# A change to a kernel

A Trainium2 kernel in Tile. Each change is traced through the code before it is run; then its result is given, and at the end why.

## The inputs

From the reference program:

~~~python
D_MODEL = 1024
BATCH = 1
SEQ = 512
DEPTH = 2
N_MIXERS = 2
EPS = 1e-6
LRU_WIDTH = 1280
LRU_BLOCKS = 10
LRU_BLOCK_W = LRU_WIDTH // LRU_BLOCKS
LRU_CONV = 4
LRU_C = 8.0
N_HEADS = 16
HEAD_DIM = 64
N_KV = 4
GROUP = N_HEADS // N_KV
N_BRANCH = 3
CMP_BLOCK = 32
CMP_STRIDE = 16
CMP_HIDDEN = 256
SEL_BLOCK = 64
N_SELECT = 8
WINDOW = 512
Q_BLOCK = 64
FORCED_BONUS = 1e4
NEG = -1e30
Q_COLS = N_HEADS * HEAD_DIM
KV_COLS = 2 * N_KV * HEAD_DIM
NSA_IN = Q_COLS + N_BRANCH * KV_COLS + N_BRANCH * N_HEADS
D_FF = 3072
FFN_CONV = 3
kernel_name = "hybrid_rglru_nsa_convffn"
_drawn_inputs = setup_inputs
def setup_inputs(seed: int = 0) -> dict:
    key = jax.random.key(seed)
    ks = iter(jax.random.split(key, 32))
    n_a = len(range(0, DEPTH, N_MIXERS))
    n_b = len(range(1, DEPTH, N_MIXERS))
    def nrm(shape, scale):
        return jax.random.normal(next(ks), shape, jnp.float32) * scale
    def gain(shape):
        return 1.0 + nrm(shape, 0.05)
    x = nrm((BATCH, SEQ, D_MODEL), 1.0)
    lru_norm_g = gain((n_a, D_MODEL))
    lru_w_in = nrm((n_a, D_MODEL, 2 * LRU_WIDTH), D_MODEL ** -0.5)
    lru_conv_w = nrm((n_a, LRU_CONV, LRU_WIDTH), LRU_CONV ** -0.5)
    lru_conv_b = nrm((n_a, LRU_WIDTH), 0.02)
    lru_gate_w = nrm((n_a, 2, LRU_BLOCKS, LRU_BLOCK_W, LRU_BLOCK_W), LRU_BLOCK_W ** -0.5)
    lru_gate_b = nrm((n_a, 2, LRU_WIDTH), 0.1)
    a_c = jax.random.uniform(next(ks), (n_a, LRU_WIDTH), jnp.float32, 0.9, 0.999)
    s = a_c ** (1.0 / LRU_C)
    lru_a_param = jnp.log(s) - jnp.log1p(-s)
    lru_w_out = nrm((n_a, LRU_WIDTH, D_MODEL), LRU_WIDTH ** -0.5)
    nsa_norm_g = gain((n_b, D_MODEL))
    nsa_w_in = nrm((n_b, D_MODEL, NSA_IN), D_MODEL ** -0.5)
    nsa_cmp_pos = nrm((n_b, 2, CMP_BLOCK, HEAD_DIM), 0.1)
    nsa_cmp_w1 = nrm((n_b, 2, CMP_BLOCK * HEAD_DIM, CMP_HIDDEN), (CMP_BLOCK * HEAD_DIM) ** -0.5)
    nsa_cmp_b1 = nrm((n_b, 2, CMP_HIDDEN), 0.02)
    nsa_cmp_w2 = nrm((n_b, 2, CMP_HIDDEN, HEAD_DIM), CMP_HIDDEN ** -0.5)
    nsa_w_out = nrm((n_b, Q_COLS, D_MODEL), Q_COLS ** -0.5)
    ffn_norm_g = gain((DEPTH, D_MODEL))
    ffn_w_in = nrm((DEPTH, D_MODEL, 2 * D_FF), D_MODEL ** -0.5)
    ffn_conv_w = nrm((DEPTH, FFN_CONV, D_FF), FFN_CONV ** -0.5)
    ffn_conv_b = nrm((DEPTH, D_FF), 0.02)
    ffn_w_out = nrm((DEPTH, D_FF, D_MODEL), D_FF ** -0.5)
    final_norm_g = gain((D_MODEL,))
    return {"x": x, "lru_norm_g": lru_norm_g, "lru_w_in": lru_w_in, "lru_conv_w": lru_conv_w,
            "lru_conv_b": lru_conv_b, "lru_gate_w": lru_gate_w, "lru_gate_b": lru_gate_b,
            "lru_a_param": lru_a_param, "lru_w_out": lru_w_out, "nsa_norm_g": nsa_norm_g,
            "nsa_w_in": nsa_w_in, "nsa_cmp_pos": nsa_cmp_pos, "nsa_cmp_w1": nsa_cmp_w1,
            "nsa_cmp_b1": nsa_cmp_b1, "nsa_cmp_w2": nsa_cmp_w2, "nsa_w_out": nsa_w_out,
            "ffn_norm_g": ffn_norm_g, "ffn_w_in": ffn_w_in, "ffn_conv_w": ffn_conv_w,
            "ffn_conv_b": ffn_conv_b, "ffn_w_out": ffn_w_out, "final_norm_g": final_norm_g}
def setup_inputs(seed=0):
    import zlib
    import numpy as np
    out = dict(_drawn_inputs(seed))
    spreads = {}
    factors = {'lru_gate_b': 3.014, 'nsa_norm_g': 2.73, 'nsa_cmp_b1': 8.0, 'ffn_conv_b': 3.863}
    for name, (base, spread) in spreads.items():
        noise = np.random.default_rng([zlib.crc32(name.encode()), seed]).standard_normal(out[name].shape)
        drawn = base * np.exp(spread * noise) if base else spread * noise
        out[name] = __import__('jax').numpy.asarray(drawn.astype(out[name].dtype))
    for name, factor in factors.items():
        out[name] = (out[name] * factor).astype(out[name].dtype)
    return out
~~~

## The kernel

This version passes the check below. Parts that the changes do not touch are left out, as marked.

~~~python
from contextlib import ExitStack
import numpy as np
import concourse.bass as bass
import concourse.bacc as bacc
import concourse.tile as tile
from concourse import mybir
from concourse.bass_utils import run_bass_kernel_spmd
F32 = mybir.dt.float32
F32R = mybir.dt.float32r
AF = mybir.ActivationFunctionType
ALU = mybir.AluOpType
AX = mybir.AxisListType
NEG = -1e30
NT = 512
KD = 8
NB = 10
NF = 24
DMA = 3
NP = 10
ORD = (3, 0, 2, 1)
BASE = 10
HP = 100
KA, DEF = 8, 5
FILL = ((-.1, .2), (.2, .5), (.66, .8), (.8, 1.), (1., 1.18), (1.18, 1.36), (1.36, 1.54), (1.68, 1.8),
        (1.8, 2.), (2., 2.25), (2.66, 2.8)) + ((2.3, 2.45), (2.45, 2.6)) + tuple(
            (2.8 + .19 * m, 2.99 + .19 * m) for m in range(6))
SLOPE = [2.0 ** (-0.5 * (h + 1)) for h in range(16)]
P_LRUG, P_NSAG, P_FFNG, P_FING = 0, 8, 16, 32
P_CW, P_CB, P_GB, P_AP = 40, 80, 90, 110
P_FW, P_FB = 120, 264
P_B1, P_POS = 312, 316
P_END = 380
C_ID, C_D, C_DC, C_SC, C_ROW, C_ONE, C_SL = 0, 128, 640, 768, 776, 777, 778
C_END = 794
def constants():
    c = np.zeros((128, C_END), np.float32)
    p = np.arange(128)[:, None]
    c[:, C_ID:C_ID + 128] = np.eye(128)
    d = np.arange(512)[None] - 384 - p
    c[:, C_D:C_D + 512] = np.where(d <= 0, d, NEG)
    for i in range(4):
        t = 128 * i + p
        j = np.arange(32)[None]
        dd = np.where((16 * j + 31 <= t) & (j < 31), 16 * j + 15.5 - t, NEG)
        c[:, C_DC + 32 * i:C_DC + 32 * i + 32] = dd
# ... lines 46 to 48 left out
    c[:, C_ROW] = np.arange(128) >= 31
    c[:, C_ONE] = 1.0
    c[:, C_SL:C_SL + 16] = SLOPE
    return c
class Trunk:
    def __init__(self, ctx, tc, a, stages):
        self.ctx, self.tc, self.a, self.stages = ctx, tc, a, stages
        self.nc = tc.nc
        nc = self.nc
        self.T, self.V, self.S, self.G = nc.tensor, nc.vector, nc.scalar, nc.gpsimd
        ep = lambda **k: ctx.enter_context(tc.tile_pool(**k))
        self.cp = ep(name="cp", bufs=1)
        self.wp = ep(name="wp", bufs=2)
        self.np_ = ep(name="np", bufs=2)
    def plan(self):
        a, w = self.a, []
        nsa = (0, 0)
        if "lru" in self.stages:
            gw = lambda n: (a["lru_gate"][n], 256, True)
            for n in range(NB):
                w.append((a["lru_in"][n], 1024, True))
                w.append((a["lru_in"][NB + n], 1024, True))
                if n > 0:
                    w.append(gw(n - 1))
            oa = [(a["lru_oa"][m], 128 * KA, True) for m in range(KD)]
            ob = [(a["lru_ob"][m], 128 * (NB - KA), True) for m in range(KD)]
            w += [gw(NB - 1)] + oa[:DEF] + ob[:DEF]
            for m in range(DEF, KD):
                w += [oa[m], ob[m]]
        for l in range(2):
            if l == 1 and "nsa" in self.stages:
                n0 = len(w)
                w += self.nsa_plan()
                nsa = (n0, len(w) + DMA)
            if f"ffn{l}" in self.stages:
                for f in range(NF):
                    w.append((a["ffn_in"][l, f], 1024, True))
                    w.append((a["ffn_in"][l, NF + f], 1024, True))
                for m in range(KD):
                    for c in range(3):
                        w.append((a["ffn_out"][l, m, c], 1024, True))
        self.ws, self.wi, self.wd, self.wsp = w, 0, 0, 0
        self.wraw, self.wt = {}, {}
        self.wx_in = lambda i: not nsa[0] <= i < nsa[1]
        self.spl = 2
    def wtile(self, i, dt, name):
        if i % 3 == 2 and self.wx_in(i):
            return self.wx.tile([128, 1024], dt, name=name + "x")
        return self.wp.tile([128, 1024], dt, name=name)
    def _dma(self, i):
        src, n, sp = self.ws[i]
        raw = self.wtile(i, F32, "wraw")
        self.nc.sync.dma_start(raw[:, :n], src)
        self.wraw[i] = raw
    def _split(self, i):
        src, n, sp = self.ws[i]
        raw = self.wraw.pop(i)
        hi = self.wtile(i, F32R, "whi")
        lo = self.wtile(i, F32R, "wlo")
        self.S.activation(hi[:, :n], raw[:, :n], AF.Copy)
        self.V.tensor_sub(lo[:, :n], raw[:, :n], hi[:, :n].bitcast(F32))
        self.wt[i] = (hi, lo)
    def w(self):
        i = self.wi
        self.wi += 1
        while self.wd < min(i + DMA, len(self.ws)):
            self._dma(self.wd)
            self.wd += 1
        while self.wsp < min(i + 1 + self.spl, len(self.ws)):
            with self.tc.high_priority(offset=HP):
                self._split(self.wsp)
            self.wsp += 1
        return self.wt.pop(i)
    def mm3(self, ps, wh, wl, xh, xl, first, last):
        mm = self.T.matmul
        mm(ps, wh, xh, start=first, stop=False)
        mm(ps, wh, xl, start=False, stop=False)
        mm(ps, wl, xh, start=False, stop=last)
    def proj(self, ps, w, xs, ks, nk=KD, M=128, off=0):
        hi, lo = w
        for j, k in enumerate(ks):
            xh, xl = xs[k]
            sl = slice(j * M, (j + 1) * M)
            self.mm3(ps, hi[:, sl], lo[:, sl], xh, xl, k == 0, k == nk - 1)
    def tact(self, out, in_, func, **k):
        ins = self.S.activation(out, in_, func, **k)
        ins = getattr(ins, "ins", ins)
        grp = {AF.Tanh: AF.Sigmoid}.get(func, func)
        if grp == self.tgrp:
            deps = [] if self.manual else self.tins[:1]
        else:
            deps, self.tins, self.tgrp = self.tins, [], grp
        for d in deps:
            self.tc.add_manual_dep(ins, d, mybir.DependencyInfo(
                mybir.DependencyClass.NoSync, mybir.DependencyReason.DATA), reason="table order")
        self.tins.append(ins.name)
    def norm_begin(self, gcol):
        self.gcol = gcol
        self.ssum = self.np_.tile([128, NT], F32, name="ssum", bufs=1)
        self.xs = [None] * KD
    def norm_add(self, k, split=True):
        if split:
            self.norm_split(k)
        self.norm_sq(k)
    def norm_split(self, k):
        x = self.x[k]
        g = self.prm[:, self.gcol + k:self.gcol + k + 1]
        xh = self.cp.tile([128, NT], F32R, name=f"xh{k}")
        xl = self.cp.tile([128, NT], F32R, name=f"xl{k}")
        self.S.activation(xh, x, AF.Copy, scale=g)
        self.V.scalar_tensor_tensor(xl, x, g, xh.bitcast(F32), op0=ALU.mult, op1=ALU.subtract)
        self.xs[k] = (xh, xl)
    def norm_sq(self, k):
        x = self.x[k]
        if k == 0:
            self.S.activation(self.ssum, x, AF.Square)
        else:
            sq = self.np_.tile([128, NT], F32, name="sq")
            self.S.activation(sq, x, AF.Square)
            self.V.tensor_add(self.ssum, self.ssum, sq)
    def norm_finish(self, newps):
        T, V = self.T, self.V
        for k in self.sqpend:
            self.norm_sq(k)
        self.sqpend = []
        ps = newps()
        for t in range(4):
            T.matmul(ps[:, t:t + 1], self.ssum[:, 128 * t:128 * t + 128],
                     self.cst[:, C_ONE:C_ONE + 1], start=True, stop=True)
        v = self.np_.tile([128, 4], F32, name="nv", bufs=1)
        V.tensor_scalar(v, ps[:, :4], 1.0 / 1024.0, 1e-6, op0=ALU.mult, op1=ALU.add)
        self.rtok = self.np_.tile([128, 4], F32, name="rtok", bufs=1)
        self.G.tensor_tensor(self.rtok, v, self.mhalf, op=ALU.pow)
    def norm_spread(self, newps):
        T = self.T
        ps = newps()
        for t in range(4):
            T.matmul(ps[:, 128 * t:128 * t + 128], self.rtok[:, t:t + 1].to_broadcast([128, 128]),
                     self.ident, start=True, stop=True)
        self.rbc = self.np_.tile([128, NT], F32, name="rbc", bufs=1)
        self.S.activation(self.rbc, ps, AF.Copy)
    def start(self):
        nc, a = self.nc, self.a
        self.prm = self.cp.tile([128, P_END], F32, name="prm")
        self.cst = self.cp.tile([128, C_END], F32, name="cst")
        self.x = [self.cp.tile([128, NT], F32, name=f"x{k}") for k in range(KD)]
        self.plan()
        self.tins, self.tgrp, self.manual = [], None, False
        self.mhalf = self.cp.tile([128, 4], F32, name="mhalf")
        self.V.memset(self.mhalf, -0.5)
        warm = self.cp.tile([128, 4], F32, name="warm")
        self.S.activation(warm, self.mhalf, AF.Copy)
        nc.scalar.dma_start(self.prm, a["prm"])
        for k in range(KD):
            nc.sync.dma_start(self.x[k], a["x"][k])
            if k in (0, 3):
                self._dma(self.wd)
                self.wd += 1
        nc.scalar.dma_start(self.cst, a["cst"])
        self.ident = self.cst[:, C_ID:C_ID + 128]
    def run(self):
        wx = ExitStack()
        extra = lambda: wx.enter_context(self.tc.tile_pool(name="wx", bufs=1))
        self.wx = extra()
        self.start()
        st = self.stages
        g0 = {"lru": P_LRUG, "ffn0": P_FFNG, "nsa": P_NSAG, "ffn1": P_FFNG + 8}
        seq = [s for s in ("lru", "ffn0", "nsa", "ffn1") if s in st]
        self.norm_begin(g0[seq[0]])
        self.sqpend = list(range(KD))
        for k in range(KD):
            self.norm_split(k)
            if k in (0, 4):
                self._split(self.wsp)
                self.wsp += 1
        for s, nx in zip(seq, seq[1:] + [None]):
            self.next_g = g0[nx] if nx else P_FING
            self.next_split = nx is not None
            if s == "lru":
                self.lru()
            elif s == "nsa":
                wx.close()
                self.spl = 1
                self.nsa()
                self.wx = extra()
                self.spl = 2
            else:
                self.ffn(int(s[-1]))
        if self.next_split or seq[-1][:3] != "ffn":
            with self.tc.tile_pool(name="fin_ps", bufs=2, space=bass.MemoryType.PSUM) as fp:
                for _ in self.final(slice(0, NT), lambda: fp.tile([128, NT], F32, name="acc")):
                    pass
        wx.close()
    def resid(self, m, ps, last=True):
        self.V.tensor_add(self.x[m], ps, self.x[m])
        if last:
            if m == 0:
                self.norm_begin(self.next_g)
            self.norm_add(m, self.next_split)
    def final(self, ts, newps, sq=None):
        T, V, prm = self.T, self.V, self.prm
        n = (ts.stop - ts.start) // 128
        parts = [self.ssum[:, ts]] + ([sq] if sq is not None else [])
        ps = newps()
        for t in range(n):
            for j, p in enumerate(parts):
                T.matmul(ps[:, t:t + 1], p[:, 128 * t:128 * t + 128], self.cst[:, C_ONE:C_ONE + 1],
                         start=(j == 0), stop=(j == len(parts) - 1))
        v = self.np_.tile([128, 4], F32, name="fv")
        V.tensor_scalar(v[:, :n], ps[:, :n], 1.0 / 1024.0, 1e-6, op0=ALU.mult, op1=ALU.add)
        rt = self.np_.tile([128, 4], F32, name="frt")
        self.G.tensor_tensor(rt[:, :n], v[:, :n], self.mhalf[:, :n], op=ALU.pow)
        yield
        ps = newps()
        for t in range(n):
            T.matmul(ps[:, 128 * t:128 * t + 128], rt[:, t:t + 1].to_broadcast([128, 128]),
                     self.ident, start=True, stop=True)
        for k in range(KD):
            x = self.x[k][:, ts]
            if "raw" not in self.stages:
                V.scalar_tensor_tensor(x, x, prm[:, P_FING + k:P_FING + k + 1], ps[:, :128 * n],
                                       op0=ALU.mult, op1=ALU.mult)
            (self.nc.scalar if k % 2 else self.nc.sync).dma_start(self.a["out"][k][:, ts], x)
    def lru(self):
        S, V, G, T, prm = self.S, self.V, self.G, self.T, self.prm
        with ExitStack() as s:
            hp = s.enter_context(self.tc.tile_pool(name="lru_h", bufs=1))
            p = s.enter_context(self.tc.tile_pool(name="lru_t", bufs=2))
            acc = s.enter_context(self.tc.tile_pool(name="lru_ps", bufs=6, space=bass.MemoryType.PSUM))
            col = lambda c: prm[:, c:c + 1]
            newacc = lambda: acc.tile([128, NT], F32, name="acc")
            py, px, pg = {}, {}, {}
            y, xc, xcs, r, ig, u, sq = {}, {}, {}, {}, {}, {}, {}
            hy = {}
            def project(d, n):
                d[n] = acc.tile([128, NT], F32, name="acc")
                self.proj(d[n], self.w(), self.xs, range(KD))
            def yev(n):
                y[n] = hp.tile([128, NT], F32R, name=f"hh{n}").bitcast(F32)
                V.tensor_mul(y[n], py[n], self.rbc)
            def conv(n):
                xr = p.tile([128, NT], F32, name="xr")
                V.tensor_mul(xr, px[n], self.rbc)
                xc[n] = p.tile([128, NT], F32, name="xc", bufs=3)
                S.activation(xc[n], xr, AF.Identity, scale=col(P_CW + 30 + n), bias=col(P_CB + n))
                for k in (2, 1, 0):
                    d = 3 - k
                    V.scalar_tensor_tensor(xc[n][:, d:], xr[:, :NT - d], col(P_CW + 10 * k + n),
                                           xc[n][:, d:], op0=ALU.mult, op1=ALU.add)
                ch = p.tile([128, NT], F32R, name="ch")
                cl = p.tile([128, NT], F32R, name="cl")
                S.activation(ch, xc[n], AF.Copy)
                V.tensor_sub(cl, xc[n], ch.bitcast(F32))
                xcs[n] = (ch, cl)
            def gate_mm(n):
                hi, lo = self.w()
                pg[n] = []
                for j in range(2):
                    ps = acc.tile([128, NT], F32, name="pg", bufs=2)
                    sl = slice(128 * j, 128 * j + 128)
                    self.mm3(ps, hi[:, sl], lo[:, sl], *xcs[n], True, True)
                    pg[n].append(ps)
            def gate_act(n):
                r[n] = hp.tile([128, NT], F32R, name=f"hl{n}").bitcast(F32)
                ig[n] = p.tile([128, NT], F32, name="ig", bufs=6)
                self.tact(r[n], pg[n][0], AF.Sigmoid, bias=col(P_GB + n))
                self.tact(ig[n], pg[n][1], AF.Sigmoid, bias=col(P_GB + 10 + n))
                u[n] = p.tile([128, NT], F32, name="u", bufs=6)
                self.tact(u[n], r[n], AF.Tanh, scale=self.sp[:, 0, n:n + 1])
                G.tensor_mul(ig[n], ig[n], xc[n])
            def exps(ns):
                for n in ns:
                    self.tact(r[n], r[n], AF.Exp, scale=self.sp[:, 1, n:n + 1])
            def sqrts(ns):
                for n in ns:
                    sq[n] = p.tile([128, NT], F32, name="sqr", bufs=5)
                    self.tact(sq[n], u[n], AF.Sqrt)
            def gelus(ns):
                for n in ns:
                    self.tact(y[n], y[n], AF.Gelu_apprx_tanh)
            def back1(n):
                V.scalar_tensor_tensor(u[n], r[n], 1.0, u[n], op0=ALU.add, op1=ALU.mult)
                S.activation(r[n], u[n], AF.Copy, scale=-1.0, bias=1.0)
                V.tensor_mul(ig[n], ig[n], sq[n])
            def back2(n):
                V.scalar_tensor_tensor(ig[n], r[n], 1.0, ig[n], op0=ALU.add, op1=ALU.mult)
                V.tensor_tensor_scan(u[n], r[n], ig[n], 0.0, op0=ALU.mult, op1=ALU.add)
                G.tensor_mul(u[n], u[n], y[n])
            def back3(n):
                hh = hp.tile([128, NT], F32R, name=f"hh{n}")
                hl = hp.tile([128, NT], F32R, name=f"hl{n}")
                S.activation(hh, u[n], AF.Copy)
                V.tensor_sub(hl, u[n], hh.bitcast(F32))
                hy[n] = (hh, hl)
            groups = [[n, n + 1] for n in range(0, NB, 2)]
            late = []
            def at(d, *fs):
                while len(late) <= d:
                    late.append([])
                late[d] += fs
            def tick():
                if late:
                    for f in late.pop(0):
                        f()
            def burst(ns):
                at(0, lambda: exps(ns))
                at(1, lambda: sqrts(ns))
                at(2, lambda: gelus(ns))
                for j, n in enumerate(ns):
                    at(2 + j, lambda n=n: back1(n))
                    at(3 + j, lambda n=n: back2(n))
                    at(4 + j, lambda n=n: back3(n))
            last = {g[-1]: g for g in groups}
            for n in range(NB):
                project(py, n)
                if n > 0:
                    conv(n - 1)
                if n > 1:
                    gate_act(n - 2)
                    if n - 2 in last:
                        burst(last[n - 2])
                tick()
                project(px, n)
                if n > 0:
                    gate_mm(n - 1)
                if n == 0:
                    self.norm_finish(newacc)
                    self.norm_spread(newacc)
                    self.sp = self.softplus(hp)
                yev(n)
                tick()
            def outp(ps, ks):
                hi, lo = self.w()
                for j, k in enumerate(ks):
                    sl = slice(j * 128, j * 128 + 128)
                    self.mm3(ps, hi[:, sl], lo[:, sl], *hy[k], k == 0, k == NB - 1)
            conv(NB - 1)
            gate_act(NB - 2)
            if NB - 2 in last:
                burst(last[NB - 2])
# ... lines 389 to 396 left out
            for m in range(DEF):
                po[m] = acc.tile([128, NT], F32, name="acc")
# ... lines 399 to 402 left out
            for m in range(DEF, KD):
                po[m] = acc.tile([128, NT], F32, name="acc")
# ... lines 405 to 407 left out
    def softplus(self, hp):
        V, S = self.V, self.S
        t = lambda nm: hp.tile([128, NB], F32, name="sp_" + nm)
        z, nz, mx, ab, ex = t("z"), t("nz"), t("mx"), t("ab"), t("ex")
        V.tensor_scalar(z, self.prm[:, P_AP:P_AP + NB], -1.0, None, op0=ALU.mult)
        V.tensor_scalar(mx, z, 0.0, None, op0=ALU.max)
        V.scalar_tensor_tensor(ab, z, -1.0, z, op0=ALU.mult, op1=ALU.max)
        self.tact(ex, ab, AF.Exp, scale=-1.0)
        d, q, q2, po = t("d"), t("q"), t("q2"), t("po")
        V.tensor_scalar(d, ex, 2.0, None, op0=ALU.add)
        V.reciprocal(d, d)
        V.tensor_mul(q, ex, d)
        V.tensor_mul(q2, q, q)
        V.tensor_scalar(po, q2, 2.0 / 17.0, 2.0 / 15.0, op0=ALU.mult, op1=ALU.add)
        for k in (13, 11, 9, 7, 5, 3, 1):
            V.tensor_mul(po, po, q2)
            V.tensor_scalar(po, po, 2.0 / k, None, op0=ALU.add)
        V.tensor_mul(po, po, q)
        V.tensor_add(po, po, mx)
        sp = hp.tile([128, 2, NB], F32, name="sp")
        V.tensor_scalar(sp[:, 0], po, 4.0, None, op0=ALU.mult)
        V.tensor_scalar(sp[:, 1], po, -8.0, None, op0=ALU.mult)
        return sp
    def ffn(self, l):
        S, V, prm = self.S, self.V, self.prm
        col = lambda c: prm[:, c:c + 1]
        with ExitStack() as s:
            hp = s.enter_context(self.tc.tile_pool(name=f"ffn_h{l}", bufs=1))
            p = s.enter_context(self.tc.tile_pool(name=f"ffn_t{l}", bufs=2))
            acc = s.enter_context(self.tc.tile_pool(name=f"ffn_ps{l}", bufs=8, space=bass.MemoryType.PSUM))
            h = []
            for f in range(NF):
                pa = acc.tile([128, NT], F32, name="acc")
                self.proj(pa, self.w(), self.xs, range(KD))
                newacc = lambda: acc.tile([128, NT], F32, name="acc")
                if f == 0:
                    self.norm_finish(newacc)
                pb = acc.tile([128, NT], F32, name="acc")
                self.proj(pb, self.w(), self.xs, range(KD))
                if f == 0:
                    self.norm_spread(newacc)
                ar = p.tile([128, NT], F32, name="ar")
                V.tensor_mul(ar, pa, self.rbc)
                t = p.tile([128, NT], F32, name="t")
                c = P_FW + 72 * l + f
# ... lines 453 to 458 left out
                b = p.tile([128, NT], F32, name="b")
                V.tensor_mul(b, pb, self.rbc)
                V.tensor_mul(b, b, t)
                hh = hp.tile([128, NT], F32R, name=f"fh{f}")
                hl = hp.tile([128, NT], F32R, name=f"fl{f}")
                S.activation(hh, b, AF.Copy)
                V.tensor_sub(hl, b, hh.bitcast(F32))
                h.append((hh, hl))
            for m in range(KD if self.next_split else KD - 1):
                ps = newacc()
                for c in range(3):
                    self.proj(ps, self.w(), h, range(8 * c, 8 * c + 8), nk=NF)
                self.resid(m, ps)
            if not self.next_split:
                m = KD - 1
                ws = [self.w() for c in range(3)]
                fin = iter(())
                for hf in range(2):
                    ts = slice(256 * hf, 256 * hf + 256)
                    hs = [(a[:, ts], b[:, ts]) for a, b in h]
                    ps = newacc()
                    for c in range(3):
                        self.proj(ps[:, :256], ws[c], hs, range(8 * c, 8 * c + 8), nk=NF)
                        next(fin, None)
                    V.tensor_add(self.x[m][:, ts], ps[:, :256], self.x[m][:, ts])
                    sq = self.np_.tile([128, NT], F32, name="sq")
                    S.activation(sq[:, :256], self.x[m][:, ts], AF.Square)
                    fin = self.final(ts, newacc, sq[:, :256])
                for _ in fin:
                    pass
    def nsa_plan(self):
        a = self.a
        i = lambda m: (a["nsa_in"][m], 1024, True)
        w = [i(m) for m in (8, 9, 10, 11)]
        w += [(a["nsa_v"][c], 1024, True) for c in range(4)]
        w += [(a["nsa_g"], 384, True)]
        w += [i(m) for m in (12, 14, 0, 1)]
        w += [i(m) for m in (2, 3, 13, 15, 4, 5, 6, 7)]
        w += [(a["nsa_out"][h, m], 512, True) for h in range(2) for m in range(KD)]
        return w
    def nsa(self):
        S, V, G, T, prm, cst = self.S, self.V, self.G, self.T, self.prm, self.cst
        tc, a = self.tc, self.a
        with ExitStack() as s:
            kp = s.enter_context(tc.tile_pool(name="nsa_k", bufs=1))
            qp = s.enter_context(tc.tile_pool(name="nsa_q", bufs=4))
            K2h = [kp.tile([128, 2, NT], F32R, name=f"K2h{g}") for g in range(4)]
            K2l = [kp.tile([128, 2, NT], F32R, name=f"K2l{g}") for g in range(4)]
            V2 = kp.tile([128, 4, 2, 4, 128], F32R, name="V2")
            Kch = kp.tile([128, 4, 32], F32R, name="Kch")
            Kcl = kp.tile([128, 4, 32], F32R, name="Kcl")
            Vc = kp.tile([128, 4, 128], F32R, name="Vc")
            gtok = kp.tile([128, 4, 48], F32, name="gtok")
            Q = {}
            def project():
                ps = newacc()
                self.proj(ps, self.w(), self.xs, range(KD))
                return ps
            def q_parts(m, ps):
                st = {}
                def qn():
                    st["qn"] = qp.tile([128, NT], F32, name="qn", bufs=1)
                    V.scalar_tensor_tensor(st["qn"], ps(), cst[:, C_SC + m:C_SC + m + 1], self.rbc,
                                           op0=ALU.mult, op1=ALU.mult)
                def ahi():
                    qa = Q[2 * m] = qp.tile([128, NT], F32R, name="qa")
                    S.activation(qa[:64], st["qn"][:64], AF.Copy)
                def bhi():
                    qb = Q[2 * m + 1] = qp.tile([128, NT], F32R, name="qb")
                    S.activation(qb[64:], st["qn"][64:], AF.Copy)
                def alo():
                    qa = Q[2 * m]
                    V.tensor_sub(qa[64:], st["qn"][:64], qa[:64].bitcast(F32))
                def blo():
                    qb = Q[2 * m + 1]
                    V.tensor_sub(qb[:64], st["qn"][64:], qb[64:].bitcast(F32))
                return [(0, "V", qn), (1, "S", ahi), (2, "S", bhi), (2, "V", alo), (3, "V", blo)]
            def k_parts(br, j, ps):
                st = {}
                def kn():
                    st["kn"] = qp.tile([128, NT], F32, name="qn", bufs=1)
                    V.tensor_mul(st["kn"], ps(), self.rbc)
                def hi(gg, o):
                    S.activation(K2h[2 * j + gg][64 * o:64 * o + 64, br], st["kn"][64 * gg:64 * gg + 64], AF.Copy)
                def lo(gg, o):
                    g = 2 * j + gg
                    V.tensor_sub(K2l[g][64 * o:64 * o + 64, br], st["kn"][64 * gg:64 * gg + 64],
                                 K2h[g][64 * gg:64 * gg + 64, br].bitcast(F32))
                r = [(0, "V", kn)]
                for n, (gg, o) in enumerate(((0, 0), (1, 1), (0, 1), (1, 0))):
                    r.append((1 + n, "S", lambda gg=gg, o=o: hi(gg, o)))
                    r.append((2 + n, "V", lambda gg=gg, o=o: lo(gg, o)))
                return r
            def q_tile(m):
                ps = project()
                for d, e, f in q_parts(m, lambda: ps):
                    f()
            def k_tile(br, j):
                ps = project()
                for d, e, f in k_parts(br, j, lambda: ps):
                    f()
            cs = s.enter_context(ExitStack())
            cp = cs.enter_context(tc.tile_pool(name="nsa_c", bufs=1))
            accp = cs.enter_context(tc.tile_pool(name="nsa_acc", bufs=4, space=bass.MemoryType.PSUM))
            newacc = lambda: accp.tile([128, NT], F32, name="acc")
            vps = cs.enter_context(tc.tile_pool(name="nsa_vps", bufs=1, space=bass.MemoryType.PSUM))
            Gt = [cp.tile([128, 16, 4, 31], F32, name=f"G{kv}") for kv in range(2)]
            for kv in range(2):
                for j in range(2):
                    ps = project()
                    if kv == 0 and j == 0:
                        self.norm_finish(newacc)
                        self.norm_spread(newacc)
                    t0 = cp.tile([128, NT], F32, name="t0", bufs=2)
                    V.tensor_mul(t0, ps, self.rbc)
                    tv = t0.rearrange("p (c l) -> p l c", l=16)
                    for gg in range(2):
                        b = 64 * gg
                        for par in range(2):
                            ob = 64 * par
                            for hf in range(2):
                                src = tv[b:b + 64, par::2, hf:hf + 31]
                                pc = P_POS + 32 * kv + 16 * par + 8 * hf
                                pos = prm[b:b + 64, pc:pc + 8].unsqueeze(2).to_broadcast([64, 8, 31])
                                eng = V if hf == 0 else G
                                eng.tensor_add(Gt[kv][ob:ob + 64, 8 * hf:8 * hf + 8, 2 * j + gg, :],
                                               src, pos)
            pv = [vps.tile([128, NT], F32, name=f"v{t}") for t in range(4)]
            for c in range(4):
                hi, lo = self.w()
                for kk in range(2):
                    k = 2 * c + kk
                    xh, xl = self.xs[k]
                    sl = slice(512 * kk, 512 * kk + 512)
                    for t in range(4):
                        ts = slice(128 * t, 128 * t + 128)
                        T.matmul(pv[t], xh[:, ts], hi[:, sl], start=(k == 0), stop=False)
                        T.matmul(pv[t], xh[:, ts], lo[:, sl], start=False, stop=False)
                        T.matmul(pv[t], xl[:, ts], hi[:, sl], start=False, stop=(k == 7))
            for t in range(4):
                rt = self.rtok[:, t:t + 1]
                pvv = pv[t].rearrange("p (b g d) -> p b g d", b=2, g=4)
                hi = V2[:, t, :, :, 0:64]
                S.activation(hi, pvv, AF.Copy, scale=rt)
                V.scalar_tensor_tensor(V2[:, t, :, :, 64:128], pvv, rt, hi.bitcast(F32),
                                       op0=ALU.mult, op1=ALU.subtract)
            hi, lo = self.w()
            pg = newacc()
            for k in range(KD):
                xh, xl = self.xs[k]
                sl = slice(48 * k, 48 * k + 48)
                self.mm3(pg[:48], hi[:, sl], lo[:, sl], xh, xl, k == 0, k == 7)
            gT = qp.tile([128, NT], F32, name="qn", bufs=1)
            V.tensor_mul(gT[:48], pg[:48], self.rbc[:48])
            self.tact(gT[:48], gT[:48], AF.Sigmoid)
            pt = newacc()
            for t in range(4):
                T.transpose(pt[:, 48 * t:48 * t + 48], gT[:48, 128 * t:128 * t + 128], self.ident[:48, :48])
            V.tensor_copy(gtok, pt[:, :192].rearrange("p (t c) -> p t c", t=4))
            V.tensor_scalar(gtok[:, 0, 0:16], gtok[:, 0, 0:16], cst[:, C_ROW:C_ROW + 1], None, op0=ALU.mult)
            for br in range(2):
                k_tile(br, 0)
            hid = []
            w1 = []
            for kv in range(2):
                pm = [newacc() for _ in range(2)]
                for c in range(4):
                    raw = cp.tile([128, 1024], F32, name="w1", bufs=3)
                    self.nc.sync.dma_start(raw, a["cmp_w1"][kv, c])
                    for jj in range(4):
                        j = 4 * c + jj
                        for m in range(2):
                            T.matmul(pm[m][:, :124], raw[:, 256 * jj + 128 * m:256 * jj + 128 * m + 128],
                                     Gt[kv][:, j].rearrange("p g c -> p (g c)"),
                                     start=(j == 0), stop=(j == 15))
                hd = cp.tile([128, 2, 4, 32], F32, name=f"hid{kv}")
                V.memset(hd[:, :, :, 31:32], 0.0)
                for m in range(2):
                    self.tact(hd[:, m, :, :31], pm[m][:, :124].rearrange("p (g c) -> p g c", g=4),
                              AF.Gelu_apprx_tanh, bias=prm[:, P_B1 + 2 * kv + m:P_B1 + 2 * kv + m + 1])
                hid.append(hd)
            w2 = cp.tile([128, 512], F32, name="w2")
            self.nc.sync.dma_start(w2, a["cmp_w2"])
            pk = newacc()
            for m in range(2):
                T.matmul(pk[:, :128], w2[:, 128 * m:128 * m + 128],
                         hid[0][:, m].rearrange("p g c -> p (g c)"), start=(m == 0), stop=(m == 1))
            Kcf = Kch.rearrange("p g c -> p (g c)")
            S.activation(Kcf, pk[:, :128], AF.Copy)
            V.tensor_sub(Kcl.rearrange("p g c -> p (g c)"), pk[:, :128], Kcf.bitcast(F32))
            hv4 = cp.tile([128, 2, 4, 4, 32], F32, name="hv4")
            for m in range(2):
                V.tensor_copy(hv4[:, m], hid[1][:, m].unsqueeze(2).to_broadcast([128, 4, 4, 32]))
            pk = newacc()
            for g in range(4):
                for m in range(2):
                    T.matmul(pk[:, 64 * g:64 * g + 64], hv4[:, m, g].rearrange("p r c -> p (r c)"),
                             w2[:, 256 + 128 * m:256 + 128 * m + 64], start=(m == 0), stop=(m == 1))
            pkv = pk[:, :256].rearrange("p (g d) -> p g d", g=4)
            S.activation(Vc[:, :, :64], pkv, AF.Copy)
            V.tensor_sub(Vc[:, :, 64:], pkv, Vc[:, :, :64].bitcast(F32))
            q_tile(0)
            q_tile(1)
            cs.close()
            ap_ = s.enter_context(tc.tile_pool(name="nsa_a", bufs=2))
            ps_ = s.enter_context(tc.tile_pool(name="nsa_ps", bufs=1, space=bass.MemoryType.PSUM))
            newT = lambda: ps_.tile([128, NT], F32, name="pT", bufs=3)
            newS = lambda: ps_.tile([128, NT], F32, name="pS", bufs=2)
            newP = lambda dt: ap_.tile([128, NT], dt, name="P", bufs=NP)
            oT = {}
            Vz = ap_.tile([128, 4, 128], F32R, name="Vz", bufs=1)
            G.memset(Vz.bitcast(F32), 0.0)
            todo = {}
            def at(step, eng, f):
                todo.setdefault(step, {}).setdefault(eng, []).append(f)
            Pc, Ps, Po = {}, {}, {}
            afill = lambda: ps_.tile([128, NT], F32, name="fill", bufs=1)
            def compressed(g, s0, d):
# ... lines 677 to 679 left out
                def qk(i):
                    if i == 0:
                        st["pc"] = afill()
                    for r in range(4):
                        lq = Q[4 * g + r][:, 128 * i:128 * i + 128]
                        co = st["pc"][:, 128 * i + 32 * r:128 * i + 32 * r + 32]
                        T.matmul(co, lq, Kch[:, g], start=True, stop=False)
                        T.matmul(co, lq, Kcl[:, g], start=False, stop=True)
                def add():
                    st["X"] = ap_.tile([128, NT], F32, name="X", bufs=1)
                    dt = cst[:, C_DC:C_DC + 128].rearrange("p (i c) -> p i c", c=32)
                    V.tensor_add(v4(st["X"]), v4(st["pc"]), dt.unsqueeze(2).to_broadcast([128, 4, 4, 32]))
                def mx():
                    st["mx"] = ap_.tile([128, 16], F32, name="mx", bufs=1)
                    V.reduce_max(st["mx"], v3(st["X"]), axis=AX.X)
                def sub():
                    V.tensor_sub(v3(st["X"]), v3(st["X"]), st["mx"].unsqueeze(2).to_broadcast([128, 16, 32]))
                def slope():
                    sl = cst[:, C_SL + 4 * g:C_SL + 4 * g + 4].unsqueeze(2).to_broadcast([128, 4, 32])
                    for i in range(4):
                        G.tensor_mul(v4(st["X"])[:, i], v4(st["X"])[:, i], sl)
                def norm():
                    sm = st["sm"] = ap_.tile([128, 4, 4], F32, name="smc", bufs=1)
                    V.reduce_sum(sm.rearrange("p i r -> p (i r)"), v3(st["X"]), axis=AX.X)
                    V.reciprocal(sm, sm)
                    V.tensor_mul(sm, sm, gtok[:, :, 4 * g:4 * g + 4])
                def scale():
                    sm = st["sm"].rearrange("p i r -> p (i r)").unsqueeze(2)
                    G.tensor_mul(v3(st["X"]), v3(st["X"]), sm.to_broadcast([128, 16, 32]))
                def tr():
                    st["pt"] = newT()
                    for i in range(4):
                        ts = slice(128 * i, 128 * i + 128)
                        T.transpose(st["pt"][:, ts], st["X"][:, ts], self.ident)
                def hi():
                    ph = ap_.tile([128, NT], F32R, name="ch", bufs=1)
                    S.activation(ph, st["pt"], AF.Copy)
                    Pc[g] = [ph]
                def lo():
                    pl = ap_.tile([128, NT], F32R, name="cl", bufs=1)
                    V.tensor_sub(pl, st["pt"], Pc[g][0].bitcast(F32))
                    Pc[g].append(pl)
                    for r in range(4):
                        q = slice(32 * r, 32 * r + 32)
                        V.tensor_copy(Vz[q, r], Vc[q, g].bitcast(F32))
# ... lines 725 to 737 left out
            def scores(u, steps):
# ... lines 739 to 744 left out
                def qk(b):
                    st["sp", b] = newS()
                    for r in range(b * per, b * per + per):
                        lq = Q[4 * g + r][:, qs]
                        so = st["sp", b][:, n * (r % per):n * (r % per) + n]
                        T.matmul(so, lq, K2h[g][:, br, :n], start=True, stop=False)
                        T.matmul(so, lq, K2l[g][:, br, :n], start=False, stop=True)
                def red(b):
                    if b == 0:
                        st["sm"] = ap_.tile([128, 4], F32, name="sm", bufs=3)
                        st["nm"] = ap_.tile([128, 4], F32, name="nm")
                        st["c"] = ap_.tile([128, 4], F32, name="c", bufs=3)
                    pt = newP(F32)
                    for r in range(b * per, b * per + per):
                        o = n * (r % per)
                        Ps[u].append(pt[:, o:o + n])
                        V.tensor_tensor_reduce(pt[:, o:o + n], st["sp", b][:, o:o + n],
                                               cst[:, C_D + 384 - 128 * i:C_D + 512], -SLOPE[4 * g + r],
                                               3e38, ALU.add, ALU.min, accum_out=st["nm"][:, r:r + 1])
                def ex(b):
                    for r in range(b * per, b * per + per):
                        pp = Ps[u][r]
                        self.tact(pp, pp, AF.Exp, scale=-1.0, bias=st["nm"][:, r:r + 1],
                                  accum_out=st["sm"][:, r:r + 1])
                def cc(r0, r1):
                    c = st["c"][:, r0:r1]
                    gc = 16 * (br + 1) + 4 * g
                    V.reciprocal(c, st["sm"][:, r0:r1])
                    V.tensor_mul(c, c, gtok[:, i, gc + r0:gc + r1])
                def sc(r):
                    G.tensor_scalar(Ps[u][r], Ps[u][r], st["c"][:, r:r + 1], 1.0, op0=ALU.mult, op1=ALU.mult)
# ... lines 776 to 789 left out
            def values(u, steps):
# ... lines 791 to 793 left out
                def tr(kt):
                    st["t", kt] = newT()
                    for r in range(4):
                        T.transpose(st["t", kt][:, 128 * r:128 * r + 128],
                                    Ps[u][r][:, 128 * kt:128 * kt + 128], self.ident)
                def hi(kt):
                    st["h", kt] = ap_.tile([128, NT], F32R, name="ph", bufs=3)
                    S.activation(st["h", kt], st["t", kt], AF.Copy)
                def lo(kt):
                    st["l", kt] = self.np_.tile([128, NT], F32R, name="sq")
                    V.tensor_sub(st["l", kt], st["t", kt], st["h", kt].bitcast(F32))
                def pv(kt):
                    if br == 0 and kt == 0:
                        Po[g, i] = ps_.tile([128, NT], F32, name="pO", bufs=2)
                    po = Po[g, i]
                    last = br == 1 and kt == i
                    T.matmul(po, V2[:, kt, br, g], st["h", kt], start=(br == 0 and kt == 0), stop=False)
                    if last:
                        for r in range(4):
                            for pc in Pc[g]:
                                T.matmul(po[:, 128 * r:128 * r + 128], Vz[:, r], pc[:, qs],
                                         start=False, stop=False)
                    T.matmul(po, V2[:, kt, br, g], st["l", kt], start=False, stop=last)
# ... lines 817 to 825 left out
                def tmp():
                    st["tmp"] = self.np_.tile([128, 4, 128], F32, name="ssum", bufs=1)
                    S.activation(st["tmp"][:64], pov()[64:], AF.Copy)
                def add():
                    st["o"] = ap_.tile([128, 2, 128], F32, name="Ou", bufs=1)
                    for e in range(2):
                        V.tensor_add(st["o"][64 * e:64 * e + 64], pov()[:64, e::2], st["tmp"][:64, e::2])
                def ohi():
                    if g not in oT:
                        pl_, hn, ln = (ap_, f"oh{g}", f"ol{g}") if g < 2 else (kp, f"K2h{g - 2}", f"K2l{g - 2}")
                        oT[g] = (pl_.tile([128, 2, NT], F32R, name=hn, bufs=1),
                                 pl_.tile([128, 2, NT], F32R, name=ln, bufs=1))
                    S.activation(oT[g][0][:, :, qs], st["o"], AF.Copy)
                def olo():
                    oh, ol = oT[g]
                    V.tensor_sub(ol[:, :, qs], st["o"], oh[:, :, qs].bitcast(F32))
# ... lines 842 to 845 left out
            def proj_in(kind, x):
                def run(steps):
                    st = {}
                    def ch(k):
                        if k == 0:
                            st["ps"], st["w"] = afill(), self.w()
                        hi, lo = st["w"]
                        sl = slice(128 * k, 128 * k + 128)
                        self.mm3(st["ps"], hi[:, sl], lo[:, sl], *self.xs[k], k == 0, k == KD - 1)
                    for k in range(KD):
                        at(steps[k], "T", lambda k=k: ch(k))
                    s1 = steps[-1] + 1
                    if kind == "q":
                        parts = q_parts(x, lambda: st["ps"])
                    else:
                        parts = k_parts(*x, lambda: st["ps"])
                    for d, e, f in parts:
                        at(s1 + d, e, f)
                return KD, run
            def proj_out(hf, m, newps):
                def run(steps):
                    st = {}
                    def ch(j):
                        if j == 0:
                            st["ps"], st["w"] = newps(), self.w()
                        hi, lo = st["w"]
                        sl = slice(128 * j, 128 * j + 128)
                        oh, ol = oT[2 * hf + j // 2]
                        self.mm3(st["ps"], hi[:, sl], lo[:, sl], oh[:, j % 2], ol[:, j % 2], j == 0, j == 3)
                    for j in range(4):
                        at(steps[j], "T", lambda j=j: ch(j))
                    at(steps[-1] + 1, "V", lambda: self.resid(m, st["ps"], last=(hf == 1)))
# ... lines 878 to 938 left out
def body(tc, a, stages=("lru", "ffn0", "nsa", "ffn1")):
    with ExitStack() as ctx:
        Trunk(ctx, tc, a, stages).run()
# ... lines 942 to 948 left out
    prm = [col(f["lru_norm_g"][0]), col(f["nsa_norm_g"][0]), col(f["ffn_norm_g"][0]),
           col(f["ffn_norm_g"][1]), col(f["final_norm_g"])]
# ... lines 951 to 985 left out
def kernel(**inputs):
    nc = bacc.Bacc("TRN2", target_bir_lowering=False, num_devices=1)
    arrays, a = {}, {}
    for name, v in pack(inputs).items():
        arrays[f"in_{name}_dram"] = v
        a[name] = nc.dram_tensor(f"in_{name}_dram", v.shape, mybir.dt.from_np(v.dtype),
                                 kind="ExternalInput").ap()
    a["out"] = nc.dram_tensor("out_0_dram", (8, 128, 512), F32, kind="ExternalOutput").ap()
# ... lines 994 to 999 left out
~~~

## The check

Each version is built for the chip and then run in the instruction-level simulator with its race detector on. The run must end, and the outputs must be finite and agree with the reference within bounds. A version can fail by a data race, a semaphore race, a deadlock, NaN or inf, wrong values, a read of memory that it has not written, or a refusal by the build. The simulator fills memory that was never written with NaN and refuses most reads of bytes that still belong to an earlier tile. Tile gives a tile its slot at its first write; tiles of one tag take their slots in the order in which the code first writes them, while other ready work may be reordered; a deadlock over slots is found when the kernel is built.

## Change 1, to the kernel above

~~~diff
--- before.py
+++ after.py
@@ -16,6 +16,8 @@
 NB = 10
 NF = 24
 DMA = 3
+WARM = 10
+KG = 5
 NP = 10
 ORD = (3, 0, 2, 1)
 BASE = 10
@@ -68,8 +70,10 @@
             for n in range(NB):
                 w.append((a["lru_in"][n], 1024, True))
                 w.append((a["lru_in"][NB + n], 1024, True))
-                if n > 0:
+                if n > 1:
                     w.append(gw(n - 1))
+                if n == 1:
+                    w.append(gw(0))
             oa = [(a["lru_oa"][m], 128 * KA, True) for m in range(KD)]
             ob = [(a["lru_ob"][m], 128 * (NB - KA), True) for m in range(KD)]
             w += [gw(NB - 1)] + oa[:DEF] + ob[:DEF]
@@ -98,15 +102,17 @@
     def _dma(self, i):
         src, n, sp = self.ws[i]
         raw = self.wtile(i, F32, "wraw")
-        self.nc.sync.dma_start(raw[:, :n], src)
         self.wraw[i] = raw
+        if i > 0:
+            self.nc.sync.dma_start(raw[:, :n], src)
     def _split(self, i):
         src, n, sp = self.ws[i]
         raw = self.wraw.pop(i)
         hi = self.wtile(i, F32R, "whi")
         lo = self.wtile(i, F32R, "wlo")
-        self.S.activation(hi[:, :n], raw[:, :n], AF.Copy)
-        self.V.tensor_sub(lo[:, :n], raw[:, :n], hi[:, :n].bitcast(F32))
+        for c in ([slice(0, n // 2), slice(n // 2, n)] if i == 0 else [slice(0, n)]):
+            self.S.activation(hi[:, c], raw[:, c], AF.Copy)
+            self.V.tensor_sub(lo[:, c], raw[:, c], hi[:, c].bitcast(F32))
         self.wt[i] = (hi, lo)
     def w(self):
         i = self.wi
@@ -149,7 +155,7 @@
     def norm_add(self, k, split=True):
         if split:
             self.norm_split(k)
-        self.norm_sq(k)
+        self.norm_sq(k, k == 0)
     def norm_split(self, k):
         x = self.x[k]
         g = self.prm[:, self.gcol + k:self.gcol + k + 1]
@@ -158,9 +164,9 @@
         self.S.activation(xh, x, AF.Copy, scale=g)
         self.V.scalar_tensor_tensor(xl, x, g, xh.bitcast(F32), op0=ALU.mult, op1=ALU.subtract)
         self.xs[k] = (xh, xl)
-    def norm_sq(self, k):
+    def norm_sq(self, k, first):
         x = self.x[k]
-        if k == 0:
+        if first:
             self.S.activation(self.ssum, x, AF.Square)
         else:
             sq = self.np_.tile([128, NT], F32, name="sq")
@@ -168,13 +174,13 @@
             self.V.tensor_add(self.ssum, self.ssum, sq)
     def norm_finish(self, newps):
         T, V = self.T, self.V
-        for k in self.sqpend:
-            self.norm_sq(k)
-        self.sqpend = []
         ps = newps()
+        parts = [self.ssum] + ([self.ssum2] if self.ssum2 is not None else [])
+        self.ssum2 = None
         for t in range(4):
-            T.matmul(ps[:, t:t + 1], self.ssum[:, 128 * t:128 * t + 128],
-                     self.cst[:, C_ONE:C_ONE + 1], start=True, stop=True)
+            for j, s in enumerate(parts):
+                T.matmul(ps[:, t:t + 1], s[:, 128 * t:128 * t + 128], self.cst[:, C_ONE:C_ONE + 1],
+                         start=(j == 0), stop=(j == len(parts) - 1))
         v = self.np_.tile([128, 4], F32, name="nv", bufs=1)
         V.tensor_scalar(v, ps[:, :4], 1.0 / 1024.0, 1e-6, op0=ALU.mult, op1=ALU.add)
         self.rtok = self.np_.tile([128, 4], F32, name="rtok", bufs=1)
@@ -198,14 +204,27 @@
         self.V.memset(self.mhalf, -0.5)
         warm = self.cp.tile([128, 4], F32, name="warm")
         self.S.activation(warm, self.mhalf, AF.Copy)
-        nc.scalar.dma_start(self.prm, a["prm"])
+        self._dma(0)
+        src, n, _ = self.ws[0]
+        h0, h1 = slice(0, n // 2), slice(n // 2, n)
+        nc.scalar.dma_start(self.prm[:, :P_CW], a["prm"][:, :P_CW])
+        nc.sync.dma_start(self.wraw[0][:, h0], src[:, h0])
         for k in range(KD):
             nc.sync.dma_start(self.x[k], a["x"][k])
-            if k in (0, 3):
-                self._dma(self.wd)
-                self.wd += 1
+            if k == 1:
+                nc.sync.dma_start(self.wraw[0][:, h1], src[:, h1])
+            if k == 4:
+                self._dma(1)
+                self.wd = 2
         nc.scalar.dma_start(self.cst, a["cst"])
+        nc.scalar.dma_start(self.prm[:, P_CW:], a["prm"][:, P_CW:])
         self.ident = self.cst[:, C_ID:C_ID + 128]
+    def warm_up(self, newps, n):
+        z = self.np_.tile([128, NT], F32R, name="ssum", bufs=1)
+        self.V.memset(z.bitcast(F32), 0.0)
+        ps = newps()
+        for _ in range(n):
+            self.T.matmul(ps, z[:, :128], z, start=True, stop=True)
     def run(self):
         wx = ExitStack()
         extra = lambda: wx.enter_context(self.tc.tile_pool(name="wx", bufs=1))
@@ -215,9 +234,16 @@
         g0 = {"lru": P_LRUG, "ffn0": P_FFNG, "nsa": P_NSAG, "ffn1": P_FFNG + 8}
         seq = [s for s in ("lru", "ffn0", "nsa", "ffn1") if s in st]
         self.norm_begin(g0[seq[0]])
-        self.sqpend = list(range(KD))
+        self.ssum2 = self.np_.tile([128, NT], F32, name="rbc", bufs=1)
         for k in range(KD):
             self.norm_split(k)
+            if k < KG:
+                sq = self.ssum2 if k == 0 else self.np_.tile([128, NT], F32, name="sq")
+                self.G.tensor_mul(sq, self.x[k], self.x[k])
+                if k > 0:
+                    self.G.tensor_add(self.ssum2, self.ssum2, sq)
+            else:
+                self.norm_sq(k, k == KG)
             if k in (0, 4):
                 self._split(self.wsp)
                 self.wsp += 1
@@ -277,6 +303,7 @@
             acc = s.enter_context(self.tc.tile_pool(name="lru_ps", bufs=6, space=bass.MemoryType.PSUM))
             col = lambda c: prm[:, c:c + 1]
             newacc = lambda: acc.tile([128, NT], F32, name="acc")
+            self.warm_up(newacc, WARM)
             py, px, pg = {}, {}, {}
             y, xc, xcs, r, ig, u, sq = {}, {}, {}, {}, {}, {}, {}
             hy = {}
@@ -360,7 +387,8 @@
                     at(4 + j, lambda n=n: back3(n))
             last = {g[-1]: g for g in groups}
             for n in range(NB):
-                project(py, n)
+                if n != 1:
+                    project(py, n)
                 if n > 0:
                     conv(n - 1)
                 if n > 1:
@@ -373,6 +401,7 @@
                     gate_mm(n - 1)
                 if n == 0:
                     self.norm_finish(newacc)
+                    project(py, 1)
                     self.norm_spread(newacc)
                     self.sp = self.softplus(hp)
                 yev(n)
~~~

### Trace

1. The diff, in order.
- Constants `WARM = 10` and `KG = 5` are added.
- `plan`: the conditions around `gw(n - 1)` are rewritten, which touches the order of the weight list.
- `_dma`: the load is skipped for `i == 0`. `_split`: item 0 is converted in two halves of 512 columns. Tags `wraw`, `whi`, `wlo`.
- `norm_add` and `norm_sq`: an explicit `first` argument replaces `k == 0`.
- `norm_finish`: `sqpend` goes, and `ssum` and `ssum2` are summed in PSUM columns 0 to 3.
- `start`: `prm` is loaded in two column ranges, weight 0 in two halves, weight 1 after `x[4]`.
- `warm_up`: new tile `z`, pool `np_`, tag `ssum`, `bufs=1`, then ten matmuls into one bank.
- `run`: `ssum2` under tag `rbc`; GpSimd squares for k = 0..4, those for k = 1..4 through tag `sq`, ScalarE squares for k = 5..7.
- `lru`: `self.warm_up(newacc, WARM)` comes before the first projection, and `project(py, 1)` moves into trip 0.

2. Weight list. Is the plan still in step with the consumers? The new plan for n = 0 gives in[0], in[10]; n = 1 gives in[1], in[11], gate 0; n = 2 gives in[2], in[12], gate 1. The consumers call `w()` for py0, px0, py1 (moved up), px1, gate 0. Trip 2 takes py2, px2, gate 1. Trip 9 takes py9, px9, gate 8, and gate 9 follows in the tail. The `if n > 1` / `if n == 1` pair appends exactly what `if n > 0` did. Item for item the sequence agrees.

3. Weight 0 and weight 1. Who writes `wraw[0]`? `start` calls `self._dma(0)`, which only registers the tile, then `nc.sync.dma_start(self.wraw[0][:, h0], src[:, h0])` and, at k = 1, the `h1` half; n is 1024, so columns 0..511 and 512..1023 are covered. At k = 4 `_dma(1)` issues a real load because i > 0, and `self.wd = 2`. In `run`, `_split(0)` comes at k = 0 and `_split(1)` at k = 4. Both pop existing entries, after their loads in program order. The first `w()` has i = 0 and loads up to min(3, ..), so only item 2 is fetched there. Nothing is loaded twice or left out.

4. `prm` in two pieces. `norm_split` reads columns `gcol + k` with gcol = P_LRUG = 0, so 0..7, inside `[:, :P_CW]` = 0..39. `softplus`, the convolution and the gates read columns 80 and above or 40 and above, written by the second DMA, which the code issues before them. The two ranges meet at 40, so every column has a writer.

5. GpSimd squares. `self.G.tensor_mul(sq, self.x[k], self.x[k])` works on SBUF fp32 only, so the Trainium skill's bar on GpSimd and PSUM (PSUM) is not touched. At k = 0 it writes `ssum2` whole; k = 1..4 add to it through `sq`. Each `sq` tile is read by the next GpSimd add, then free. On ScalarE, k = 5 has `first` true and writes `ssum`; k = 6 and 7 use `sq` and the VectorE add. The eight squares split 5 + 3, so the sum is complete.

6. Tag `rbc`. Does `ssum2` block the real `rbc`? `ssum2` is last read by the matmuls in `norm_finish`; `self.rbc` is first written later, by the activation in `norm_spread`. Its wait is for work that stands earlier in the code. Between them stands only `project(py, 1)`, which needs neither tile. That closes it. `self.ssum2 = None` makes later stages use a single part, and j == 0 then is both start and stop.

7. PSUM groups in `norm_finish`. For column t the `ssum` matmul starts and the `ssum2` matmul, issued directly behind it, stops. The next column's start clears the bank's bits, but column t's group is already complete, so no partial sum is overwritten.

8. Tag `ssum`. Who owns its single slot when `z` is written? `norm_begin` makes `self.ssum = self.np_.tile([128, NT], F32, name="ssum", bufs=1)`. Its first write is `self.S.activation(self.ssum, x, AF.Square)` through `norm_sq(5, True)` in `run`, before `self.lru()` is called. `warm_up` then makes `z` from the same pool `np_`, the same name `ssum`, `bufs=1`, and writes it with `self.V.memset(z.bitcast(F32), 0.0)`. So in the code's order the owner is `ssum`, and `z` is second.

9. When is `ssum` released? A tile is released after all its accessors. The last readers are the matmuls of `norm_finish` with `s[:, 128 * t:128 * t + 128]`, s = `self.ssum`. They are traced in trip n = 0 after both projections, hence after `warm_up`. So memset of `z` waits for the `norm_finish` matmuls.

10. Could those matmuls simply be brought forward by the scheduler? They write `ps = newps()`, an `acc` tile of `lru_ps`, with 6 slots. Order of first writes for tag `acc`: warm-up `ps`, py[0], px[0], the `norm_finish` `ps`, py[1], the `norm_spread` `ps`. Six slots suffice by count, but tiles of one tag are first written in code order. The first of them is written by `self.T.matmul(ps, z[:, :128], z, start=True, stop=True)`, which reads `z`. So the `norm_finish` `ps` cannot be written before the warm-up `ps` has been.

11. The chain is closed: `z` memset → release of `ssum` → `norm_finish` matmuls on `ssum` → first write of their `acc` tile → first write of the warm-up `ps` → warm-up matmul → `z` memset. Each link is a required one, and no engine speed or choice among ready work breaks it. Does another slot exist for `z`? `bufs=1` says no. Could `ssum` be first written after `z` instead? Its writer stands in `run`'s k loop at k = 5, ahead of `self.lru()`, so the order is fixed.

12. Remaining places. `z` and `ssum` both occupy 2 KiB per partition, so no size conflict arises. The F32R tile `z` is filled with zeros through the F32 bitcast over all 512 columns, so the warm-up matmuls would read written bytes. The ten repeats each start and stop, with M = 128 and N = 512, one bank. PSUM holds 6 `acc` + 2 `pg` = 8 banks, unchanged. With py[1] one projection earlier, the tile after the `norm_spread` `ps` reuses the warm-up slot, which has no later reader. None of these adds a fault.

13. Weighing. The weight order, the split loads, the split sum of squares and the borrowed `rbc` slot all close. The borrowed `ssum` slot does not: its live tile is needed by work that comes behind the borrower in the `acc` order. The cycle is certain on every schedule and is met when slots are assigned, before any value is computed. The forecast is a deadlock over slots found at the build.

Verdict before the run: it deadlocks (chance of passing: 4 in 100).

### Result

The version deadlocked.

~~~text
DeadlockException: Deadlock detected!
Tile wraw_377 (needed by I-378, InstDMACopy from kernel.py::107) is waiting for a slot of tag 'wraw' (without tag= or offset=, a tile's tag is its name) of pool 'wp' (bufs=2); all of that tag's slots are held by wraw_215, wraw_259.
Tile ssum_170 (needed by I-171, InstMemset from kernel.py::224) is waiting for a slot of tag 'ssum' (without tag= or offset=, a tile's tag is its name) of pool 'np' (bufs=1); all of that tag's slots are held by ssum_97.
Tile whi_217 (needed by I-219, InstActivation from kernel.py::114) is waiting for a slot of tag 'whi' (without tag= or offset=, a tile's tag is its name) of pool 'wp' (bufs=2); all of that tag's slots are held by whi_104, whi_138.
Tile wrawx_443 (needed by I-444, InstDMACopy from kernel.py::107) is waiting for a slot of tag 'wrawx' (without tag= or offset=, a tile's tag is its name) of pool 'wx' (bufs=1); all of that tag's slots are held by wrawx_347.
Tile whix_349 (needed by I-351, InstActivation from kernel.py::114) is waiting for a slot of tag 'whix' (without tag= or offset=, a tile's tag is its name) of pool 'wx' (bufs=1); all of that tag's slots are held by whix_186.
If the tiles on a line above must be live at the same time, raise bufs= for their tag or give some of them another tag.
  line 1023, in kernel: with tile.TileContext(nc) as tc:
~~~

## Trying a fix

Steps 8 to 11 found this: ssum_170, the memset's z, waits for ssum_97 on the bufs=1 tag ssum. The wraw, whi, wrawx and whix lines follow from the stalled projections. z needs a slot free before norm_finish; lru_t's tag ch supplies one without added space.

~~~diff
--- before.py
+++ after.py
@@ -220,6 +220,6 @@
         nc.scalar.dma_start(self.prm[:, P_CW:], a["prm"][:, P_CW:])
         self.ident = self.cst[:, C_ID:C_ID + 128]
-    def warm_up(self, newps, n):
-        z = self.np_.tile([128, NT], F32R, name="ssum", bufs=1)
+    def warm_up(self, pool, newps, n):
+        z = pool.tile([128, NT], F32R, name="ch")
         self.V.memset(z.bitcast(F32), 0.0)
         ps = newps()
@@ -304,5 +304,5 @@
             col = lambda c: prm[:, c:c + 1]
             newacc = lambda: acc.tile([128, NT], F32, name="acc")
-            self.warm_up(newacc, WARM)
+            self.warm_up(p, newacc, WARM)
             py, px, pg = {}, {}, {}
             y, xc, xcs, r, ig, u, sq = {}, {}, {}, {}, {}, {}, {}
~~~

z becomes the first tile of ch, which has two slots and the same shape and dtype, so its memset waits for nothing and no space is added. conv(0) takes the second slot and conv(1) needs only the warm-up matmuls to have finished. ssum then stays live until norm_finish. The remaining risk is a fault hidden by the deadlock, in the split loads, the moved projection or the zeros read as F32R; Vz is filled through a bitcast likewise. Chance of passing: 91 in 100.

The patched version passed the check.

The run confirms that the slot cycle is gone and that the lines of the other tags followed from it; the patched version was not run on a chip. The patch cures the fault: the memset no longer needs the `ssum` slot. All of the change is kept. In return the third `ch` tile, that of `conv(1)`, also waits for the warm-up matmuls. Tag `cl`, also `F32R` with two slots, would serve as well.

## Why change 1 failed

The deciding rule is the check's: tiles of one tag are first written in the order in which the code writes them. A live tile therefore blocks a later tile of its `bufs=1` tag until its readers are done, and those readers may themselves wait in another tag's order. Before the change, `norm_finish` both wrote `self.ssum`, through `sqpend`, and read it, and no other `ssum` tile came between.

On a chip. The build stops while the instructions are being ordered, so no program exists and nothing reaches a chip.

The trace in hindsight. The forecast was right. Steps 8 to 11 decided it: the one `ssum` slot, its last readers in `norm_finish`, the `acc` order, and the closed chain. The message confirms the `ssum` wait; the `acc` link is not named there and comes from the code and the stated rule. Six `acc` tiles up to `norm_spread` recount correctly.

Step 12 is false in "py[1] one projection earlier": `project(py, 1)` still follows `px[0]` and crosses no projection; it moves ahead of `norm_spread`, `softplus` and `yev(0)`. This does not touch the finding.

The patched version keeps the weight order, split loads, `ssum2` and borrowed `rbc` slot, so its pass settles those doubts for the simulator. Steps 8 to 11 rest on no left-out lines; in step 2, "gate 9 follows in the tail" does, since the call that consumes it is not printed.

To carry over. When a new tile borrows a tag whose slots are all held by live tiles, list the accesses that must finish before an owner is released. Check whether any of them needs the borrower first, for example through data or because it writes a tile that stands, in its own tag's first-write order, behind one that needs the borrower.
